# A change to a kernel

A Trainium2 kernel in Tile. Each change is traced through the code before it is run; then its result is given, and at the end why.

## The inputs

From the reference program:

~~~python
D_MODEL = 2048
BATCH = 1
SEQ = 256
DEPTH = 2
N_A_LAYERS = DEPTH // 2
N_B_LAYERS = DEPTH - N_A_LAYERS
EPS = 1e-6
SSM_EXPAND = 2
D_INNER = SSM_EXPAND * D_MODEL
SSM_HEAD_DIM = 64
SSM_HEADS = D_INNER // SSM_HEAD_DIM
SSM_GROUPS = 8
SSM_HEADS_PER_GROUP = SSM_HEADS // SSM_GROUPS
D_STATE = 128
CONV_WIDTH = 4
SSD_CHUNK = 128
D_BC = SSM_GROUPS * D_STATE
D_XBC = D_INNER + 2 * D_BC
D_IN_PROJ = D_INNER + D_XBC + SSM_HEADS
ATT_HEAD_DIM = 128
ATT_HEADS = D_MODEL // ATT_HEAD_DIM
D_ATT = ATT_HEADS * ATT_HEAD_DIM
Q_BLOCK = 128
FFN_MULT_OF = 256
D_FF = -(-8 * D_MODEL // (3 * FFN_MULT_OF)) * FFN_MULT_OF
kernel_name = 'yoco_mamba2_fox_hybrid'
_drawn_inputs = setup_inputs
def setup_inputs(seed: int = 0) -> dict:
    key = jax.random.key(seed)
    ks = jax.random.split(key, 24)
    f32 = jnp.float32
    def nrm(k, shape, scale):
        return jax.random.normal(k, shape, f32) * scale
    def gain(k, shape):
        return 1.0 + 0.02 * jax.random.normal(k, shape, f32)
    x = nrm(ks[0], (BATCH, SEQ, D_MODEL), 1.0)
    a_norm_w = gain(ks[1], (N_A_LAYERS, D_MODEL))
    a_in_proj = nrm(ks[2], (N_A_LAYERS, D_MODEL, D_IN_PROJ), D_MODEL ** -0.5)
    a_conv_w = nrm(ks[3], (N_A_LAYERS, CONV_WIDTH, D_XBC), CONV_WIDTH ** -0.5)
    a_conv_b = nrm(ks[4], (N_A_LAYERS, D_XBC), 0.02)
    dt0 = jnp.exp(jax.random.uniform(ks[5], (N_A_LAYERS, SSM_HEADS), f32, math.log(1e-3), math.log(1e-1)))
    a_dt_bias = dt0 + jnp.log(-jnp.expm1(-dt0))
    a_A_log = jnp.log(jax.random.uniform(ks[6], (N_A_LAYERS, SSM_HEADS), f32, 1.0, 16.0))
    a_D = 1.0 + 0.1 * jax.random.normal(ks[7], (N_A_LAYERS, SSM_HEADS), f32)
    a_gnorm_w = gain(ks[8], (N_A_LAYERS, D_INNER))
    a_out_proj = nrm(ks[9], (N_A_LAYERS, D_INNER, D_MODEL), D_INNER ** -0.5)
    kv_norm_w = gain(ks[10], (D_MODEL,))
    w_kvf = nrm(ks[11], (D_MODEL, 2 * D_ATT + ATT_HEADS), D_MODEL ** -0.5)
    b_f = jax.random.uniform(ks[12], (ATT_HEADS,), f32, 1.0, 4.0)
    k_norm_w = gain(ks[13], (ATT_HEAD_DIM,))
    b_norm_w = gain(ks[14], (N_B_LAYERS, D_MODEL))
    w_q = nrm(ks[15], (N_B_LAYERS, D_MODEL, D_ATT), D_MODEL ** -0.5)
    q_norm_w = gain(ks[16], (N_B_LAYERS, ATT_HEAD_DIM))
    w_o = nrm(ks[17], (N_B_LAYERS, D_ATT, D_MODEL), D_ATT ** -0.5)
    ffn_norm_w = gain(ks[18], (DEPTH, D_MODEL))
    w_gate_up = nrm(ks[19], (DEPTH, D_MODEL, 2 * D_FF), D_MODEL ** -0.5)
    w_down = nrm(ks[20], (DEPTH, D_FF, D_MODEL), D_FF ** -0.5)
    return {'x': x, 'a_norm_w': a_norm_w, 'a_in_proj': a_in_proj, 'a_conv_w': a_conv_w,
            'a_conv_b': a_conv_b, 'a_dt_bias': a_dt_bias, 'a_A_log': a_A_log, 'a_D': a_D,
            'a_gnorm_w': a_gnorm_w, 'a_out_proj': a_out_proj, 'kv_norm_w': kv_norm_w,
            'w_kvf': w_kvf, 'b_f': b_f, 'k_norm_w': k_norm_w, 'b_norm_w': b_norm_w,
            'w_q': w_q, 'q_norm_w': q_norm_w, 'w_o': w_o, 'ffn_norm_w': ffn_norm_w,
            'w_gate_up': w_gate_up, 'w_down': w_down}
def setup_inputs(seed=0):
    import zlib
    import numpy as np
    out = dict(_drawn_inputs(seed))
    spreads = {}
    factors = {'a_gnorm_w': 3.396,
     'kv_norm_w': 8.0,
     'k_norm_w': 8.0,
     'b_norm_w': 8.0,
     'q_norm_w': 8.0,
     'ffn_norm_w': 3.52}
    for name, (base, spread) in spreads.items():
        noise = np.random.default_rng([zlib.crc32(name.encode()), seed]).standard_normal(out[name].shape)
        drawn = base * np.exp(spread * noise) if base else spread * noise
        out[name] = jnp.asarray(drawn.astype(out[name].dtype))
    for name, factor in factors.items():
        out[name] = (out[name] * factor).astype(out[name].dtype)
    return out
~~~

## The kernel

This version passes the check below. Parts that the changes do not touch are left out, as marked.

~~~python
from collections import deque
from contextlib import ExitStack
import concourse.bass as bass
import concourse.tile as tile
from concourse import mybir
from concourse.masks import make_identity, make_upper_triangular
from concourse._compat import with_exitstack
F32 = mybir.dt.float32
F32R = mybir.dt.float32r
AF = mybir.ActivationFunctionType
ALU = mybir.AluOpType
AX = mybir.AxisListType
PSUM = bass.MemoryType.PSUM
DRAM = bass.MemoryType.DRAM
P = 128
T = 256
NT = T // P
DM = 2048
KD = DM // P
NB = 512
DI = 4096
G = 8
NH = 64
HPG = NH // G
HD = 64
DFF = 5632
NFB = DFF // NB
AH = 16
EPS = 1e-6
SCALE = 128.0 ** -0.5
BIG = 1e30
KT = 4
WOUT, DN0, DN1 = (4, 6), (3, 7), (3, 6, 9)
WARM = 9
RAW = 6
SPL = 4
PACE = 8
LAT = 0.4
STEP = 1.3
AHEAD = (4.0, 4.0, 4.0)
C_AN, C_F0, C_KV, C_BN, C_F1 = 0, 16, 32, 48, 64
C_GN = 80
C_QW, C_KW = 112, 113
C_CW = 114
NCOLS = C_CW + 48 * 5
R_DTB, R_AL, R_D, R_BF = 0, 64, 128, 192
NROWS = 208
class Do(tuple):
    def __add__(self, other):
        return Do(tuple(self) + tuple(other))
def E(us):
    return Do((("E", us, None),))
def V(us):
    return Do((("V", us, None),))
def A(us, table=None):
    return Do((("A", us, table),))
def Q(us):
    return Do((("Q", us, None),))
EXP, SILU = "exp", "silu"
SYNC = object()
EVAC = object()
class Task:
    def __init__(self, gen, queue, ready=0.0):
        self.gen, self.queue, self.ready = gen, queue, ready
        self.done, self.evac, self.sync, self.on, self.last = False, False, False, None, "E"
class Flow:
    def __init__(self):
        self.urgent, self.mid, self.lazy = deque(), deque(), deque()
        self.at = {"E": 0.0, "A": 0.0, "V": 0.0, "Q": 0.0}
        self.table, self.current = None, None
    def spawn(self, gen, queue=None):
        q = self.urgent if queue is None else queue
        t = Task(gen, q, max(self.at["E"], self.current.ready if self.current else 0.0))
        q.append(t)
        return t
    def work(self, eng, us, ready=0.0, table=None):
        if table is not None and table != self.table:
            self.table = table
            us += 1.3
        self.at[eng] = max(self.at[eng], ready) + us
        return self.at[eng]
    def advance(self, t):
        outer, self.current = self.current, t
        t.sync = False
        try:
            v = next(t.gen)
            if isinstance(v, Task):
                t.on = v
            elif v is SYNC:
                t.sync = True
            elif v is EVAC:
                t.evac = True
            else:
                for eng, us, table in v:
# ... lines 95 to 99 left out
    def waits(self, t):
        if t.on is not None and t.on.done:
            t.ready = max(t.ready, t.on.ready)
            t.on = None
        return t.on is not None
    def pump(self):
        for q, ahead in ((self.urgent, AHEAD[0]), (self.mid, AHEAD[1]), (self.lazy, AHEAD[2])):
            while q:
                t = q[0]
                now = self.at["E"]
                if t.done:
                    q.popleft()
                elif self.waits(t) or t.ready > now + (-LAT if t.sync else ahead):
                    break
                elif max(self.at["A"], self.at["V"]) > now + ahead:
                    return
                else:
                    self.advance(t)
    def finish_all(self, lazy=True):
        for q in (self.urgent, self.mid, self.lazy) if lazy else (self.urgent, self.mid):
            while q:
                self.finish(q[-1])
                q.popleft()
    def finish(self, t, evac=False):
        while not (t.evac if evac else t.done):
            first = t.queue[0]
            if first.done:
                t.queue.popleft()
            elif self.waits(first):
                self.finish(first.on)
            else:
                self.advance(first)
class Slot:
    def __init__(self, summed=False):
        self.tile, self.task, self.summed, self.sums, self.adder = None, None, summed, None, None
class Unit:
    def __init__(self, blk, kg, src, width, ks, step=2):
        self.blk, self.kg, self.src, self.width, self.ks = blk, kg, src, width, ks
        self.pieces = [list(range(a, min(a + step, len(ks)))) for a in range(0, len(ks), step)]
        self.raw, self.dead = None, False
class Sum:
    def __init__(self, one, other):
        self.one, self.other, self.tile, self.made = one, other, None, False
class Block:
    def __init__(self, xs, done, fills=None, wcol=None):
        self.xs, self.done, self.fills, self.wcol = xs, done, fills, wcol
        self.units, self.ps, self.task, self.after = [], None, None, None
class Cross:
    def __init__(self, left, right, parts, made):
        self.left, self.right, self.parts, self.made, self.ps = left, right, parts, made, {}
        self.order = "fdcaegb" if made else "dgacebf"
class Group:
    def __init__(self, cross, units, x, first, last):
        self.cross, self.units, self.x, self.first, self.last = cross, units, x, first, last
@with_exitstack
def kernel_body(ctx: ExitStack, tc: tile.TileContext, xT_d, x_d, cols_d, rows_d, wdt_d, win_d,
# ... lines 156 to 158 left out
    const = ctx.enter_context(tc.tile_pool(name="const", bufs=1))
    slots = ctx.enter_context(tc.tile_pool(name="slots", bufs=15))
    wraw = ctx.enter_context(tc.tile_pool(name="wraw", bufs=RAW))
    wspl = ctx.enter_context(tc.tile_pool(name="wspl", bufs=SPL))
    work = ctx.enter_context(tc.tile_pool(name="work", bufs=4))
    phase = ctx.enter_context(tc.tile_pool(name="phase", bufs=1))
    small = ctx.enter_context(tc.tile_pool(name="small", bufs=4))
    acc = ctx.enter_context(tc.tile_pool(name="acc", bufs=4, space=PSUM))
    mis = ctx.enter_context(tc.tile_pool(name="mis", bufs=4, space=PSUM))
    dram = ctx.enter_context(tc.tile_pool(name="dram", bufs=1, space=DRAM))
    uid = [0]
    def nm(s):
        uid[0] += 1
        return f"{s}_{uid[0]}"
    def slot(shape, dtype=F32, name="sl"):
        return slots.tile(shape, dtype, tag="slot", name=nm(name))
    def bank(shape):
        return mis.tile(shape, F32, tag="mis", name=nm("mis"))
    def tok(name):
        return work.tile([P, NB], F32, tag="tok", name=nm(name))
    def tiny(width, name):
        return small.tile([P, width], F32, tag=f"{name}{width}", name=nm(name))
    flow = Flow()
    spawn = flow.spawn
    def split_hi(hi, src, scal=None):
        if scal is None:
            nc.scalar.copy(out=hi, in_=src)
        else:
            nc.scalar.activation(hi, src, AF.Copy, scale=scal)
    def split_lo(hi, lo, src, scal=None):
        if scal is None:
            nc.vector.tensor_tensor(out=lo, in0=src, in1=hi.bitcast(F32), op=ALU.subtract)
        else:
            nc.vector.scalar_tensor_tensor(out=lo, in0=src, scalar=scal, in1=hi.bitcast(F32),
                                           op0=ALU.mult, op1=ALU.subtract)
    def split(hi, lo, src, scal=None):
        split_hi(hi, src, scal)
        split_lo(hi, lo, src, scal)
    cols = const.tile([P, NCOLS], F32, name="cols")
    rows = const.tile([P, NROWS], F32, name="rows")
    nc.sync.dma_start(out=cols, in_=cols_d)
    table = const.tile([P, 8], F32, name="table")
    nc.vector.memset(table, 0.0)
    nc.scalar.copy(out=table, in_=table)
    ident = const.tile([P, P], F32, name="ident")
    make_identity(nc, ident)
    triu = const.tile([P, P], F32, name="triu")
    make_upper_triangular(nc, triu)
    ones = const.tile([P, P], F32, name="ones")
    nc.gpsimd.memset(ones, 1.0)
    mhalf = const.tile([P, 4], F32, name="mhalf")
    nc.gpsimd.memset(mhalf, -0.5)
    amask = const.tile([P, 2, P], F32, name="amask")
    nc.gpsimd.memset(amask, 0.0)
    nc.gpsimd.affine_select(out=amask[:, 1, :], in_=amask[:, 1, :], compare_op=ALU.is_ge, fill=-BIG,
                            base=0, pattern=[[-1, P]], channel_multiplier=1)
    h = const.tile([P, NT, DM], F32, name="h")
    def col(i):
        return cols[:, i:i + 1]
    blocks = []
    sums = []
    def halves(b, kg, src, ks):
        w = src.rearrange("p (k n) -> p k n", n=NB)
        return [Unit(b, kg, w[:, 2 * i:2 * i + 2], NB, ks[i]) for i in range(2)]
    def wide(xs, src, done, fills=None, wcol=None):
        b = Block(xs, done, fills, wcol)
        for kg in range(len(xs)):
            b.units += halves(b, kg, src[kg], ([0, 1], [2, 3]))
        blocks.append(b)
    def narrow(xs, src, width, done, wcol=None):
        b = Block(xs, done, None, wcol)
        b.units.append(Unit(b, 0, src, width, list(range(KT * len(xs))), NB // width))
        blocks.append(b)
    def pair(xs, sources, done, fills, crossed, parts, made=False):
        both = [Block(xs, d, f) for d, f in zip(done, fills)]
        x = Cross(*both, parts, made)
        order, rights = [], []
        for kg in range(len(xs)):
            us = [halves(b, kg, src[kg], ([0, 2], [1, 3])) for b, src in zip(both, sources)]
            if kg in crossed:
                if not (made and kg > crossed[0]):
                    order += rights
                    rights = []
                (b11, b21), (b12, b22) = us
                if made:
                    c, a = Sum(b22.src, b12.src), Sum(b22.src, b21.src)
                    sums.extend((c, a))
                    first = {"f": b12, "d": b21, "c": Unit(None, kg, c, NB, [1, 3]),
                             "a": Unit(None, kg, a, NB, [1, 3]), "g": b11}
                else:
                    first = {"d": b21, "g": b11, "+": b22, "f": b12}
                order.append(Group(x, first, xs[kg], kg == crossed[0], kg == crossed[-1]))
            else:
                for b, u in zip(both, us):
                    b.units += u
                order += us[0]
                rights += us[1]
        if made and len(crossed) > 1:
            n = next(i for i in range(len(order) - 1, 0, -1) if isinstance(order[i], Group))
            both[0].after = order.pop(n)
            order.append(both[0].after)
        blocks.append(order + rights)
    def next_sum(n=1):
        for _ in range(n):
            i = next((i for i, v in enumerate(sums) if not v.made), None)
            if i is None:
                return
            for v in sums[i:i + 2]:
                if v.tile is None:
                    v.tile = dram.tile([P, 2, NB], F32, name=nm("wsum"))
                    nc.gpsimd.dma_start(out=v.tile, in_=v.one)
            nc.gpsimd.dma_start(out=sums[i].tile, in_=sums[i].other, accum_op=ALU.add)
            sums[i].made = True
    def slot_of(s):
        t = None
        while t is not s.task:
            t = s.task
            flow.finish(t)
        return s.tile
    def load(u, apart=False, before=None):
        u.raw = wraw.tile([P, len(u.ks), u.width], F32, tag="wraw", name=nm("wraw"))
        src = u.src
        if isinstance(src, Sum):
            while not src.made:
                next_sum()
            src = src.tile
        for js in u.pieces if apart else [range(len(u.ks))]:
            if before is not None:
                before([u.ks[j] for j in js])
            nc.sync.dma_start(out=u.raw[:, js[0]:js[-1] + 1, :], in_=src[:, js[0]:js[-1] + 1, :])
    def split_piece(u, js):
        n = len(js)
        us = n * u.width / 1024
        ready = flow.work("V", 1.14 * us, flow.work("A", 0.95 * us, flow.at["E"]) + LAT)
        raw = u.raw[:, js[0]:js[0] + n, :]
        wcol = u.blk.wcol
        u.dead = js is u.pieces[-1]
        if u.width < NB:
            both = wspl.tile([P, n, 2, u.width], F32R, tag="whi", name=nm("whi"))
            if wcol is not None:
                nc.vector.tensor_tensor(out=raw, in0=raw, op=ALU.mult,
                                        in1=cols[:, wcol + js[0]:wcol + js[0] + n].unsqueeze(2).to_broadcast([P, n, u.width]))
            split(both[:, :, 0, :], both[:, :, 1, :], raw)
            return both, None, ready
        hi = wspl.tile([P, n, u.width], F32R, tag="whi", name=nm("whi"))
        lo = wspl.tile([P, n, u.width], F32R, tag="wlo", name=nm("wlo"))
        if wcol is None:
            split(hi, lo, raw)
        else:
            for i, j in enumerate(js):
                split(hi[:, i, :], lo[:, i, :], raw[:, i, :], col(wcol + u.kg * KT + u.ks[j]))
        return hi, lo, ready
    def split_cross(group, name):
        us = group.units
        def add(out, in0, in1):
            flow.work("V", 1.22, flow.at["E"])
            nc.vector.tensor_tensor(out=us[out].raw, in0=us[in0].raw, in1=us[in1].raw, op=ALU.add)
        if group.cross.made:
            place, dead = {"e": "c", "b": "c"}, {"f": "f", "c": "d", "a": "a", "g": "g", "b": "c"}
            early, late = {}, {"c": ("c", "c", "d"), "e": ("c", "c", "g")}
        else:
            place, dead = {"a": "d", "c": "+", "e": "d", "b": "+"}, {"c": "g", "e": "d", "b": "+", "f": "f"}
            early = {"g": ("+", "f", "+"), "c": ("d", "f", "d")}
            late = {"d": ("d", "d", "+"), "c": ("+", "g", "d")}
        src = us[place.get(name, name)].raw
        hi = wspl.tile([P, 2, NB], F32R, tag="whi", name=nm("whi"))
        lo = wspl.tile([P, 2, NB], F32R, tag="wlo", name=nm("wlo"))
# ... lines 326 to 332 left out
        if name in dead:
            us[dead[name]].dead = True
        return hi, lo, ready
    def cross_step(group, name, parts):
# ... lines 337 to 339 left out
        s = slot_of(act)
        if act.adder is not None:
            flow.finish(act.adder)
        own = {"g": x.left.ps[0], "b": x.left.ps[1], "f": x.right.ps[0]}
        if group.first:
            if name == "d":
                flow.finish_all(False)
            x.ps[name] = own[name] if name in own else bank([P, NB])
        ps = x.ps[name]
        def a_of(part, p):
            if name in "dgb":
                k, t = {"d": (1, 0), "g": (0, 0), "b": (0, 1)}[name]
                return s[:, part, 2 * p + k, t * P:(t + 1) * P]
            return act.sums[:, "acef".index(name), part, p, :]
        for p in range(2):
            xh, xl = a_of(0, p), a_of(1, p)
            nc.tensor.matmul(ps, lhsT=xh, rhs=hi[:, p, :], start=group.first and p == 0 and name not in own, stop=False)
            nc.tensor.matmul(ps, lhsT=xh, rhs=lo[:, p, :], start=False, stop=False)
            stop = name in "gb" and x.left.after is group if name in own else group.last
            nc.tensor.matmul(ps, lhsT=xl, rhs=hi[:, p, :], start=False, stop=stop and p == 1)
        if group.last and name == "e":
            spawn(x.parts(x))
        if name == "b" and x.left.after is group:
            finish_block(x.left)
        flow.work("E", STEP)
        flow.pump()
    def finish_block(b):
        b.task = spawn(b.done(b.ps))
        if b.fills is not None:
            b.fills.task = b.task
    def stream(pre_load, pre_split):
        pieces, units = [], []
        for b in blocks:
            for u in b.units if isinstance(b, Block) else b:
                if isinstance(u, Group):
                    pieces += [(u, n) for n in u.cross.order]
                    units += u.units.values()
                else:
                    pieces += [(u, ks) for ks in u.pieces]
                    units.append(u)
        parts = {}
        loaded, dead = [0], [0]
        def load_on():
            while dead[0] < len(units) and units[dead[0]].dead:
                dead[0] += 1
            while loaded[0] < min(dead[0] + RAW, len(units)):
                i = loaded[0]
                if i in pre_load:
                    pre_load[i]()
                if i % PACE == PACE - 1:
                    next_sum()
                load(units[i], i == 0, load_x0 if i < 2 else None)
                loaded[0] += 1
        def split_to(n):
            for i in range(len(parts), min(n, len(pieces))):
                u, js = pieces[i]
                if i in pre_split:
                    pre_split[i]()
                parts[i] = split_cross(u, js) if isinstance(u, Group) else split_piece(u, js)
                load_on()
        load_on()
        split_to(SPL - 1)
        held = deque()
        for i, (u, ks) in enumerate(pieces):
            split_to(i + SPL)
            if isinstance(u, Group):
                cross_step(u, ks, parts[i])
                continue
            b = u.blk
            nk = KT * len(b.xs)
            hi, lo, ready = parts[i]
            flow.work("E", 0.0, ready)
            if u.width < NB:
                if b.ps is None:
                    b.ps = bank([2 * u.width, T])
                for j, k in enumerate(u.ks[n] for n in ks):
                    both = hi[:, j].rearrange("p a n -> p (a n)")
                    s = slot_of(b.xs[k // KT])
                    nc.tensor.matmul(b.ps, lhsT=both, rhs=s[:, 0, k % KT, :], start=k == 0, stop=False)
                    nc.tensor.matmul(b.ps, lhsT=both, rhs=s[:, 1, k % KT, :], start=False, stop=k == nk - 1)
                flow.work("E", 0.22 * len(ks))
                if ks is u.pieces[-1]:
                    b.task = spawn(b.done(b.ps))
                continue
            if b.ps is None:
                held.append(b)
                if len(held) > 2:
                    flow.finish(held.popleft().task, evac=True)
                b.ps = [acc.tile([P, u.width], F32, tag="acc", name=nm("acc")) for _ in range(NT)]
            last = b.after is None and u is b.units[-1] and ks is u.pieces[-1]
            order = [(j, t) for j in range(len(ks)) for t in range(NT)]
            if last:
                order = [(j, t) for t in range(NT) for j in range(len(ks))]
            for n, (j, t) in enumerate(order):
                k = u.kg * KT + u.ks[ks[j]]
                s = slot_of(b.xs[k // KT])
                xh = s[:, 0, k % KT, t * P:(t + 1) * P]
                xl = s[:, 1, k % KT, t * P:(t + 1) * P]
                nc.tensor.matmul(b.ps[t], lhsT=xh, rhs=hi[:, j, :], start=u is b.units[0] and ks[j] == 0, stop=False)
                nc.tensor.matmul(b.ps[t], lhsT=xh, rhs=lo[:, j, :], start=False, stop=False)
                nc.tensor.matmul(b.ps[t], lhsT=xl, rhs=hi[:, j, :], start=False,
                                 stop=last and j == len(ks) - 1)
                if n % 2 == 1:
                    flow.work("E", STEP)
# ... lines 444 to 447 left out
    def rsqrt_of(ss, n, width):
        ms = tiny(width, "ms")
        nc.vector.tensor_scalar(out=ms, in0=ss, scalar1=1.0 / n, scalar2=EPS, op0=ALU.mult, op1=ALU.add)
        r = tiny(width, "rs")
        nc.gpsimd.tensor_tensor(out=r, in0=ms, in1=mhalf[:, :width], op=ALU.pow)
        return r
    def sumsq(src, out1):
        nc.scalar.activation(tok("junk"), src, AF.Square, accum_out=out1)
    def to_slot(dst, src, wcol):
        s = dst.tile = slot([P, 2, KT, T], F32R, "xT")
        for half in range(2):
# ... lines 459 to 474 left out
            if dst.summed:
                yield from sums_of(dst, half, ps, wcol)
    def sums_of(dst, half, ps, wcol):
        y = tok("y").rearrange("p (f t) -> p f t", t=T)
        for f in range(2):
            nc.scalar.activation(y[:, f], ps[:, f, :], AF.Copy, scale=col(wcol + 2 * half + f))
        yield A(0.9)
        yield from sums_from(dst, half, y)
    def sums_from(dst, half, y):
        if half == 0:
            dst.sums = slot([P, 4, 2, 2, P], F32R, "xS")
        s = tok("xsum").rearrange("p (n t) -> p n t", t=P)
        sub = ALU.subtract
        nc.vector.tensor_tensor(out=s[:, 0], in0=y[:, 1, P:], in1=y[:, 0, P:], op=sub)
        nc.vector.tensor_tensor(out=s[:, 1], in0=y[:, 1, :P], in1=y[:, 1, P:], op=sub)
        nc.vector.tensor_tensor(out=s[:, 2], in0=y[:, 1, :P], in1=s[:, 0], op=sub)
        nc.vector.tensor_tensor(out=s[:, 3], in0=y[:, 0, :P], in1=s[:, 2], op=sub)
        yield V(0.9)
        split(dst.sums[:, :, 0, half, :], dst.sums[:, :, 1, half, :], s)
        yield A(0.6) + V(0.6)
    def add_sums(dst):
        def run():
            if not dst.task.done:
                yield dst.task
            s = dst.tile
            for half in range(2):
                y = tok("y").rearrange("p (f t) -> p f t", t=T)
                part = [s[:, i, 2 * half:2 * half + 2, :].bitcast(F32) for i in range(2)]
                nc.vector.tensor_tensor(out=y, in0=part[0], in1=part[1], op=ALU.add)
                yield V(0.66)
                yield from sums_from(dst, half, y)
        dst.adder = spawn(run(), flow.lazy)
    def h_slot(dst, j, wcol):
        yield from to_slot(dst, lambda t, f: h[:, t, (4 * j + f) * P:(4 * j + f + 1) * P],
                           None if wcol is None else wcol + 4 * j)
    def softplus(v, n):
        tmp = tok("sp")
# ... lines 512 to 514 left out
        yield V(0.15) + A(0.15, EXP)
        nc.vector.tensor_scalar(out=av, in0=u, scalar1=2.0, scalar2=None, op0=ALU.add)
        nc.vector.reciprocal(out=av, in_=av)
        nc.vector.tensor_tensor(out=z, in0=u, in1=av, op=ALU.mult)
# ... lines 519 to 523 left out
        for k in range(m - 1, 0, -1):
            nc.vector.scalar_tensor_tensor(out=q, in0=q, scalar=1.0 / (2 * k + 1), in1=z2, op0=ALU.add, op1=ALU.mult)
            if k % 3 == 0:
                yield V(0.6)
        nc.vector.scalar_tensor_tensor(out=q, in0=q, scalar=1.0, in1=z, op0=ALU.add, op1=ALU.mult)
        nc.vector.tensor_scalar(out=v, in0=v, scalar1=0.0, scalar2=None, op0=ALU.max)
        nc.vector.scalar_tensor_tensor(out=v, in0=q, scalar=2.0, in1=v, op0=ALU.mult, op1=ALU.add)
        yield V(0.6)
    def of_h(j):
        return [[h[:, t, i * NB:(i + 1) * NB] for t in range(NT)] for i in (j, j + 1)]
    def tt(out, in0, in1, op=ALU.add):
        nc.vector.tensor_tensor(out=out, in0=in0, in1=in1, op=op)
        return V(0.66)
    def parts_to_h(j):
        def run(x):
            m, ((l0, l1), (r0, r1)), sub = x.ps, of_h(j), ALU.subtract
            v, w = tok("d"), tok("w")
            nc.scalar.copy(out=v, in_=m["d"])
            yield A(0.48)
            yield tt(l0, l0, v)
            yield tt(v, m["e"], v, sub)
            yield tt(w, m["a"], v)
            yield tt(v, m["c"], v, sub)
            yield tt(r0, r0, w)
            yield tt(w, w, m["c"], sub)
            yield tt(l1, l1, v)
            yield tt(r1, r1, w)
        return run
    def out_stage(xs, w_d, wcol, crossed, summed=()):
        ss = const.tile([P, NT, 4], F32, name=nm("ss"))
        nxt = [Slot(j in summed) for j in range(4)]
        r = [None]
        def done(j):
            def run(ps):
                for t in range(NT):
                    hb = h[:, t, j * NB:(j + 1) * NB]
                    yield tt(hb, hb, ps[t])
                yield EVAC
                nxt[j].task = spawn(take(j), flow.mid)
            return run
        def take(j):
            yield SYNC
            yield from h_slot(nxt[j], j, wcol)
            for t in range(NT):
                sumsq(h[:, t, j * NB:(j + 1) * NB], ss[:, t, j:j + 1])
                yield A(0.6)
            if j == 3:
                tot = tiny(NT, "tot")
                nc.vector.tensor_reduce(out=tot, in_=ss, axis=AX.X, op=ALU.add)
                r[0] = rsqrt_of(tot, DM, NT)
        for j in (0, 2):
            pair(xs, w_d[j:j + 2], (done(j), done(j + 1)), nxt[j:j + 2], crossed, parts_to_h(j))
        return nxt, r
    def ffn_up(xs, r, gu_d, summed):
        acts = [Slot() for _ in range(NFB)]
        sub = ALU.subtract
        def parts(x):
            m = x.ps
            d, v, y, u = (tok(i) for i in ("d", "v", "y", "u"))
            x.part = d, y, v, u
            nc.scalar.copy(out=d, in_=m["d"])
            yield A(0.48)
            yield tt(v, m["e"], d, sub)
            yield tt(y, m["c"], v, sub)
            yield tt(v, m["a"], v)
            yield tt(u, v, m["c"], sub)
        def gate(x, ps):
            for t, g in enumerate(x.part[:2]):
                yield tt(g, ps[t], g)
            yield EVAC
            for t, g in enumerate(x.part[:2]):
                nc.scalar.activation(g, g, AF.Silu, scale=r[0][:, t:t + 1])
                yield A(0.6, SILU)
        def up(x, ps, nb):
            g, s = x.part[:2], x.part[2:]
            for t in range(NT):
                yield tt(s[t], ps[t], s[t])
            yield EVAC
            for t in range(NT):
                nc.vector.scalar_tensor_tensor(out=s[t], in0=s[t], scalar=r[0][:, t:t + 1], in1=g[t], op0=ALU.mult, op1=ALU.mult)
                yield V(0.66)
            yield SYNC
            yield from to_slot(acts[nb], lambda t, f: s[t][:, f * P:(f + 1) * P], None)
            if nb == NFB - 1:
                for kg in summed:
                    add_sums(acts[kg])
        for nb in range(NFB):
            x = [None]
            def took(y, x=x):
                x[0] = y
                return parts(y)
            pair(xs, gu_d[2 * nb:2 * nb + 2], (lambda ps, x=x: gate(x[0], ps), lambda ps, x=x, nb=nb: up(x[0], ps, nb)),
                 (None, acts[nb]), (1, 2) if nb < NFB - 1 else (2,), took, made=True)
        return acts
    ssm = phase.tile([P, 8, NH], F32, tag="c2", name="ssm")
    dt, a_t, acum = ssm[:, 0:2, :], ssm[:, 2:4, :], ssm[:, 4:6, :]
    aneg, ea = ssm[:, 6, :], ssm[:, 7, :]
    acT_d = dram.tile([NH, T], F32, name="acT_d")
    rstd = const.tile([P, NT], F32, name="rstd")
    xs1 = [Slot() for _ in range(4)]
    xraw = [None] * 4
    def load_x(kg):
        if kg % 2 == 0:
            xraw[kg] = slot([P, 2, KT, T], F32, "xraw")
            xraw[kg + 1] = xraw[kg]
        if kg > 0:
            nc.sync.dma_start(out=xraw[kg][:, kg % 2], in_=xT_d[:, kg * KT:(kg + 1) * KT, :])
    def load_x0(ks):
        nc.sync.dma_start(out=xraw[0][:, 0, ks[0]:ks[-1] + 1], in_=xT_d[:, ks[0]:ks[-1] + 1, :])
    def split_x(kg):
        def run():
            s = xs1[kg].tile = slot([P, 2, KT, T], F32R, "xT")
            for k in range(KT):
                split(s[:, 0, k, :], s[:, 1, k, :], xraw[kg][:, kg % 2, k, :], col(C_AN + kg * KT + k))
                yield A(0.4) + V(0.4)
        xs1[kg].task = spawn(run())
        return xs1[kg].task
    def stats():
        sq = [slot([P, 2, KT, T], F32, "sq") for _ in range(2)]
        for kg in range(4):
# ... lines 644 to 646 left out
        for a in range(2):
            nc.vector.tensor_reduce(out=red[:, a], in_=sq[a].rearrange("p g k t -> p t (g k)"), axis=AX.X, op=ALU.add)
            yield V(2.2)
        yield SYNC
        ps = bank([P, NT, 2])
# ... lines 652 to 655 left out
        ms = tiny(NT, "ms")
        nc.vector.tensor_scalar(out=ms, in0=ps[:, :, 0], scalar1=1.0 / DM, scalar2=EPS, op0=ALU.mult, op1=ALU.add)
        nc.gpsimd.tensor_tensor(out=rstd, in0=ms, in1=mhalf[:, :NT], op=ALU.pow)
        yield E(0.5) + V(0.1) + Q(0.96)
    def late_loads():
        nc.sync.dma_start(out=rows, in_=rows_d.partition_broadcast(P))
    x_v = x_d.rearrange("(t p) d -> p t d", p=P)
    def dt_done(psT):
        ps = yield from turn(psT, NH)
        for t in range(NT):
            for part, add in ((0, rows[:, R_DTB:R_DTB + NH]), (1, dt[:, t])):
                nc.vector.scalar_tensor_tensor(out=dt[:, t], in0=ps[:, t, part], scalar=rstd[:, t:t + 1],
                                               in1=add, op0=ALU.mult, op1=ALU.add)
        spawn(decay(), flow.mid)
        yield V(0.3)
    def turn(psT, n):
        raw = tok("nar")
        nc.scalar.copy(out=raw[:2 * n, :T], in_=psT)
        yield A(0.3)
        yield EVAC
        yield SYNC
        ps = bank([P, NT, 2, n])
        for t in range(NT):
            nc.tensor.transpose(ps[:, t].rearrange("p a n -> p (a n)"), raw[:2 * n, t * P:(t + 1) * P],
                                ident[:2 * n, :2 * n])
        yield E(0.2)
        return ps
# ... lines 683 to 736 left out
    btok = phase.tile([P, G, P], F32, tag="c4", name="btok")
    def bc_done(i):
        def run(ps):
            if i % 2 == 0:
                bc[i // 2] = slot([P, G, T], F32, "bc")
            dst = bc[i // 2][:, 4 * (i % 2):4 * (i % 2) + 4, :]
            yield stat[0]
            yield from conv_block(ps, 32 + 4 * i, dst)
            if i < 2:
                spawn(to_btok(i, dst), flow.mid)
        return run
    def to_btok(i, dst):
        yield SYNC
        pb = bank([P, 4, P])
        for f in range(4):
            nc.tensor.transpose(pb[:, f, :], dst[:, f, 0:P], ident)
        yield E(0.43)
        nc.scalar.copy(out=btok[:, 4 * i:4 * i + 4, :], in_=pb)
        yield A(0.5)
    xs_pair = [None] * 4
    def xs_of(g):
        return xs_pair[g // 2][:, g % 2]
    ssd_task = [None] * G
    def x_done(g):
        def run(ps):
            if g % 2 == 0:
                xs_pair[g // 2] = slot([P, 2, NT, NB], F32, "xs")
            xf = slot([P, 4, T], F32, "xf")
            yield from conv_block(ps, 4 * g, xf)
            spawn(x_back(g, xf), flow.mid)
        return run
    def x_back(g, xf):
        xg = xs_of(g)
        yield SYNC
        for t in range(NT):
            pt = bank([P, 4, P])
            for f in range(4):
                nc.tensor.transpose(pt[:, f, :], xf[:, f, t * P:(t + 1) * P], ident)
            yield E(0.43)
            nc.scalar.copy(out=xg[:, t], in_=pt.rearrange("p f q -> p (f q)"))
            yield A(0.5)
        ssd_task[g] = spawn(ssd(g), flow.lazy)
    def by_head(ap):
        return ap.rearrange("p (h d) -> p h d", d=HD)
    def per_head(ap):
        return ap.unsqueeze(2).to_broadcast([P, HPG, HD])
    def ssd(g):
# ... lines 784 to 802 left out
        cbm = phase.tile([P, NT, P], F32, tag="c15", name=nm("cbm"), bufs=4)
        nc.vector.tensor_tensor(out=cbm, in0=pc, in1=triu.unsqueeze(1).to_broadcast([P, NT, P]), op=ALU.mult)
        yield V(0.33)
        flow.current.ready = max(flow.current.ready, loaded)
# ... lines 807 to 829 left out
        for c in range(NT):
# ... lines 831 to 834 left out
            yield E(1.7)
            nc.vector.tensor_tensor(out=xg[:, c], in0=xg[:, c], in1=py, op=ALU.add)
            yield V(0.6)
        po = bank([P, NB])
        nc.tensor.matmul(po, lhsT=ct[:, P:T], rhs=x2[:, 2], start=True, stop=True)
        yield E(0.85)
        yo = x2[:, 0]
        nc.vector.tensor_tensor(out=by_head(yo), in0=by_head(po), in1=per_head(ea[:, hs]), op=ALU.mult)
        yield V(0.6)
        nc.vector.tensor_tensor(out=xg[:, 1], in0=xg[:, 1], in1=yo, op=ALU.add)
        yield V(0.6)
    ys = [Slot() for _ in range(G)]
    def z_done(g):
        def run(ps):
            if g >= 2:
                yield ys[g - 2].task
            zs = []
            for t in range(NT):
                z = tok("zs")
                nc.scalar.activation(z, ps[t], AF.Silu, scale=rstd[:, t:t + 1])
                zs.append(z)
                yield A(0.57, SILU)
            ys[g].task = spawn(gate_y(g, zs), flow.mid)
            if g == G - 1:
                for kg in WOUT:
                    add_sums(ys[kg])
        return run
    def gate_y(g, zs):
        yield ssd_task[g if g < 5 else G - 1]
        xg = xs_of(g)
        ssg = tiny(NT, "ssg")
        for t in range(NT):
            nc.vector.tensor_tensor(out=xg[:, t], in0=xg[:, t], in1=zs[t], op=ALU.mult)
            yield V(0.6)
        for t in range(NT):
            nc.scalar.activation(zs[t], xg[:, t], AF.Square, accum_out=ssg[:, t:t + 1])
            yield A(0.6)
        rg = rsqrt_of(ssg, NB, NT)
        yield V(0.08) + Q(0.96)
        for t in range(NT):
            nc.scalar.activation(xg[:, t], xg[:, t], AF.Copy, scale=rg[:, t:t + 1])
            yield A(0.6)
        yield SYNC
        yield from to_slot(ys[g], lambda t, f: xg[:, t, f * P:(f + 1) * P], C_GN + 4 * g)
    def load_h():
        for t in range(NT):
            nc.sync.dma_start(out=h[:, t], in_=x_v[:, t])
    for i in range(2):
        wide(xs1, win_d[i], bc_done(i))
    narrow(xs1, wdt_d, NH, dt_done)
    for i in range(2, 4):
        wide(xs1, win_d[i], bc_done(i))
    for g in range(G):
        wide(xs1, win_d[4 + g], x_done(g))
    for g in range(G):
        wide(xs1, win_d[12 + g], z_done(g))
    xs2, r2 = out_stage(ys, wout_d, C_F0, WOUT, summed=(1, 2))
    act0 = ffn_up(xs2, r2, gu0_d, DN0)
    xsq, r3 = out_stage(act0, dn0_d, None, DN0)
    qT, kT, cub, oT = [None] * 2, [None] * 2, [None] * 2, [Slot() for _ in range(4)]
    at = {}
    def qk_done(j, wc, dst):
        def run(ps):
            if dst is qT and j == 0:
                r3sq = at["r3sq"] = phase.tile([P, NT], F32, tag="r3sq", name="r3sq")
                nc.vector.tensor_tensor(out=r3sq, in0=r3[0], in1=r3[0], op=ALU.mult)
                at["r3"] = phase.tile([P, NT], F32, tag="r3", name="r3")
                nc.vector.tensor_copy(out=at["r3"], in_=r3[0])
            if j % 2 == 0:
                dst[j // 2] = slot([P, 8, T], F32, "qkT")
            rr, r3sq = at["r3"], at["r3sq"]
            sqs = []
            for t in range(NT):
                sq = tok("sq")
                nc.scalar.activation(sq, ps[t], AF.Square)
                sqs.append(sq)
                yield A(0.48)
            rs = []
            for t in range(NT):
                s4 = tiny(4, "s")
                nc.vector.tensor_reduce(out=s4, in_=sqs[t].rearrange("p (h d) -> p h d", d=P), axis=AX.X, op=ALU.add)
                nc.vector.tensor_scalar(out=s4, in0=s4, scalar1=r3sq[:, t:t + 1], scalar2=None, op0=ALU.mult)
                rs.append(rsqrt_of(s4, P, 4))
                yield V(0.85) + Q(0.96)
            for t in range(NT):
                nc.vector.tensor_scalar(out=rs[t], in0=rs[t], scalar1=rr[:, t:t + 1], scalar2=None, op0=ALU.mult)
                nc.vector.tensor_tensor(out=sqs[t].rearrange("p (h d) -> p h d", d=P),
                                        in0=ps[t].rearrange("p (h d) -> p h d", d=P),
                                        in1=rs[t].unsqueeze(2).to_broadcast([P, 4, P]), op=ALU.mult)
                yield V(0.75)
            yield EVAC
            yield SYNC
            for t in range(NT):
                pt = bank([P, 4, P])
                for f in range(4):
                    nc.tensor.transpose(pt[:, f, :], sqs[t][:, f * P:(f + 1) * P], ident)
                yield E(0.43)
                nc.scalar.activation(dst[j // 2][:, 4 * (j % 2):4 * (j % 2) + 4, t * P:(t + 1) * P], pt, AF.Copy,
                                     scale=col(wc))
                yield A(0.57)
            if dst is kT:
                at["k", j].done, at["k", j].ready = True, flow.current.ready
            if dst is kT and j == 0:
                for i in (0, 2):
                    at["sm", i] = spawn(softmax(i), flow.lazy)
        return run
    def f_done(psT):
        ps = yield from turn(psT, AH)
        lf = phase.tile([P, NT, AH], F32, tag="lf", name="lf")
        cum = at["cum"] = phase.tile([P, NT, AH], F32, tag="cum", name="cum")
        for t in range(NT):
            for part, add in ((0, rows[:, R_BF:R_BF + AH]), (1, lf[:, t])):
                nc.vector.scalar_tensor_tensor(out=lf[:, t], in0=ps[:, t, part], scalar=at["r3"][:, t:t + 1],
                                               in1=add, op0=ALU.mult, op1=ALU.add)
        spawn(gates(lf, cum), flow.mid)
        yield V(0.2)
    def gates(lf, cum):
# ... lines 952 to 968 left out
        cuT_d = dram.tile([AH, T], F32, name="cuT_d")
# ... lines 970 to 974 left out
    PARTS = ((0, slice(0, P)), (1, slice(P, 3 * P)))
    def softmax(h0):
# ... lines 977 to 979 left out
        if h0 == 0:
            at["cm"] = phase.tile([P, 2, 3 * P], F32, tag="c4", name="cm")
# ... lines 982 to 1012 left out
        for hh in heads:
# ... lines 1014 to 1017 left out
            at["pT", hh] = phase.tile([P, 3, P], F32, tag="c15", name=nm("pT"), bufs=4)
            nc.scalar.copy(out=at["pT", hh], in_=pp[hh])
            yield A(0.37)
    def v_done(j):
        def run(ps):
            v = slot([P, NT, NB], F32, "v")
            for t in range(NT):
                nc.scalar.activation(v[:, t], ps[t], AF.Copy, scale=at["r3"][:, t:t + 1])
                yield A(0.57)
            oT[j].task = spawn(values(j, v), flow.mid)
            if j == 2:
                add_sums(oT[j])
        return run
    def values(j, v):
        s = oT[j].tile = slot([P, 2, KT, T], F32R, "oT")
        yield SYNC
        for i in range(4):
            hh = 4 * j + i
            yield at["sm", hh - hh % 2]
            yield SYNC
            pT = at["pT", hh]
            po = bank([P, T])
            vs = [v[:, t, i * P:(i + 1) * P] for t in range(NT)]
            nc.tensor.matmul(po[:, 0:P], lhsT=vs[0], rhs=pT[:, 0, :], start=True, stop=True)
            nc.tensor.matmul(po[:, P:T], lhsT=vs[0], rhs=pT[:, 1, :], start=True, stop=False)
            nc.tensor.matmul(po[:, P:T], lhsT=vs[1], rhs=pT[:, 2, :], start=False, stop=True)
            if hh % 2 == 1 and hh + 3 < AH:
                at["sm", hh + 3] = spawn(softmax(hh + 3), flow.lazy)
            yield E(0.64)
            split(s[:, 0, i, :], s[:, 1, i, :], po)
            yield A(0.4) + V(0.4)
    for j in range(4):
        at["k", j] = Task(None, None)
    for j in range(4):
        wide(xsq, wq_d[j], qk_done(j, C_QW, qT), wcol=C_BN)
    narrow(xsq, wf_d, AH, f_done, C_KV)
    for kind, j in ("k0", "v0", "k1", "v1", "k2", "k3", "v2", "v3"):
        j = int(j)
        if kind == "k":
            wide(xsq, wk_d[j], qk_done(j, C_KW, kT), wcol=C_KV)
        else:
            wide(xsq, wv_d[j], v_done(j), wcol=C_KV)
    xs4, r4 = out_stage(oT, wo_d, C_F1, (2,), summed=(1, 2))
    act1 = ffn_up(xs4, r4, gu1_d, DN1)
    out_v = out_d.rearrange("(t p) d -> p t d", p=P)
    def final(j):
        def run(ps):
            cs = slice(j * NB, (j + 1) * NB)
            for t in range(NT):
                nc.vector.tensor_tensor(out=h[:, t, cs], in0=h[:, t, cs], in1=ps[t], op=ALU.add)
                nc.sync.dma_start(out=out_v[:, t, cs], in_=h[:, t, cs])
                yield V(0.6)
        return run
    for j in (0, 2):
        pair(act1, dn1_d[j:j + 2], (final(j), final(j + 1)), (None, None), DN1, parts_to_h(j))
    pre_load = {2 * i: (lambda i=i: load_x(i)) for i in range(4)}
    pre_load[10] = late_loads
    pre_load[24] = load_h
    pre_split = {0: lambda: flow.advance(split_x(0)), 1: lambda: flow.advance(xs1[0].task),
                 2: lambda: flow.finish(xs1[0].task)}
    for i in range(1, 4):
        pre_split[2 * i + 1] = lambda i=i: flow.finish(split_x(i))
    pre_split[8] = lambda: stat.append(spawn(stats()))
    blocks[0].units[0].pieces = [[0], [1]]
    warm = bank([P, P])
    for _ in range(WARM):
        nc.tensor.matmul(warm, lhsT=ident, rhs=ident, start=True, stop=True)
    stream(pre_load, pre_split)
PAIRED = (0, 2, 1, 3)
def _blocks(w, order=(0, 1, 2, 3)):
    import numpy as np
    k, n = w.shape
    w = w.reshape(k // 512, KT, P, n // NB, NB)[:, order]
    return np.ascontiguousarray(w.transpose(3, 0, 2, 1, 4)).reshape(n // NB, k // 512, P, KT * NB)
def _narrow(w):
    import numpy as np
    k, n = w.shape
    return np.ascontiguousarray(w.reshape(k // P, P, n).transpose(1, 0, 2))
def _cols(v):
    return v.reshape(-1, P).T
def _layout(i):
# ... lines 1099 to 1109 left out
    def gu(w):
        g, u = _blocks(w[:, :DFF], PAIRED), _blocks(w[:, DFF:], PAIRED)
        return np.stack([g, u], axis=1).reshape(2 * NFB, 4, P, KT * NB)
    kvf = i["w_kvf"]
    return {
# ... lines 1115 to 1131 left out
def kernel(**inputs):
# ... lines 1133 to 1139 left out
    for name, a in _layout(inputs).items():
        a = _np.ascontiguousarray(a)
        arrays[f"in_{name}_dram"] = a
        args.append(nc.dram_tensor(f"in_{name}_dram", a.shape, _mybir.dt.from_np(a.dtype), kind="ExternalInput").ap())
    args.append(nc.dram_tensor("out_0_dram", (T, DM), _mybir.dt.float32, kind="ExternalOutput").ap())
# ... lines 1145 to 1149 left out
~~~

## The check

Each version is built for the chip and then run in the instruction-level simulator with its race detector on. The run must end, and the outputs must be finite and agree with the reference within bounds. A version can fail by a data race, a semaphore race, a deadlock, NaN or inf, wrong values, a read of memory that it has not written, or a refusal by the build. The simulator fills memory that was never written with NaN and refuses most reads of bytes that still belong to an earlier tile. Tile gives a tile its slot at its first write; tiles of one tag take their slots in the order in which the code first writes them, while other ready work may be reordered; a deadlock over slots is found when the kernel is built.

## Change 1, to the kernel above

~~~diff
--- before.py
+++ after.py
@@ -34,7 +34,7 @@
 WARM = 9
 RAW = 6
 SPL = 4
-PACE = 8
+PACE = (224, 6, 12)
 LAT = 0.4
 STEP = 1.3
 AHEAD = (4.0, 4.0, 4.0)
@@ -258,17 +258,15 @@
             both[0].after = order.pop(n)
             order.append(both[0].after)
         blocks.append(order + rights)
-    def next_sum(n=1):
-        for _ in range(n):
-            i = next((i for i, v in enumerate(sums) if not v.made), None)
-            if i is None:
-                return
-            for v in sums[i:i + 2]:
-                if v.tile is None:
-                    v.tile = dram.tile([P, 2, NB], F32, name=nm("wsum"))
-                    nc.gpsimd.dma_start(out=v.tile, in_=v.one)
-            nc.gpsimd.dma_start(out=sums[i].tile, in_=sums[i].other, accum_op=ALU.add)
-            sums[i].made = True
+    def next_sum():
+        new = next((v for v in sums if v.tile is None), None)
+        old = next((v for v in sums if v.tile is not None and not v.made), None)
+        if new is not None:
+            new.tile = dram.tile([P, 2, NB], F32, name=nm("wsum"))
+            nc.sync.dma_start(out=new.tile, in_=new.one)
+        if old is not None:
+            nc.gpsimd.dma_start(out=old.tile, in_=old.other, accum_op=ALU.add)
+            old.made = True
     def slot_of(s):
         t = None
         while t is not s.task:
@@ -386,7 +384,8 @@
                 i = loaded[0]
                 if i in pre_load:
                     pre_load[i]()
-                if i % PACE == PACE - 1:
+                pace = PACE[1] if i < PACE[0] else PACE[2]
+                if i % pace == pace - 1:
                     next_sum()
                 load(units[i], i == 0, load_x0 if i < 2 else None)
                 loaded[0] += 1
@@ -549,7 +548,7 @@
             yield tt(l1, l1, v)
             yield tt(r1, r1, w)
         return run
-    def out_stage(xs, w_d, wcol, crossed, summed=()):
+    def out_stage(xs, w_d, wcol, crossed, summed=(), later=()):
         ss = const.tile([P, NT, 4], F32, name=nm("ss"))
         nxt = [Slot(j in summed) for j in range(4)]
         r = [None]
@@ -571,6 +570,8 @@
                 tot = tiny(NT, "tot")
                 nc.vector.tensor_reduce(out=tot, in_=ss, axis=AX.X, op=ALU.add)
                 r[0] = rsqrt_of(tot, DM, NT)
+                for kg in later:
+                    add_sums(nxt[kg])
         for j in (0, 2):
             pair(xs, w_d[j:j + 2], (done(j), done(j + 1)), nxt[j:j + 2], crossed, parts_to_h(j))
         return nxt, r
@@ -585,12 +586,15 @@
             yield A(0.48)
             yield tt(v, m["e"], d, sub)
             yield tt(y, m["c"], v, sub)
+        def parts_of_up(x):
+            m, v, u = x.ps, *x.part[2:]
             yield tt(v, m["a"], v)
             yield tt(u, v, m["c"], sub)
         def gate(x, ps):
             for t, g in enumerate(x.part[:2]):
                 yield tt(g, ps[t], g)
             yield EVAC
+            yield from parts_of_up(x)
             for t, g in enumerate(x.part[:2]):
                 nc.scalar.activation(g, g, AF.Silu, scale=r[0][:, t:t + 1])
                 yield A(0.6, SILU)
@@ -611,9 +615,11 @@
             x = [None]
             def took(y, x=x):
                 x[0] = y
+                if xs[1].adder is not None:
+                    flow.finish(xs[1].adder)
                 return parts(y)
             pair(xs, gu_d[2 * nb:2 * nb + 2], (lambda ps, x=x: gate(x[0], ps), lambda ps, x=x, nb=nb: up(x[0], ps, nb)),
-                 (None, acts[nb]), (1, 2) if nb < NFB - 1 else (2,), took, made=True)
+                 (None, acts[nb]), (1, 2) if 0 < nb < NFB - 1 else (2,), took, made=True)
         return acts
     ssm = phase.tile([P, 8, NH], F32, tag="c2", name="ssm")
     dt, a_t, acum = ssm[:, 0:2, :], ssm[:, 2:4, :], ssm[:, 4:6, :]
@@ -888,7 +894,7 @@
         wide(xs1, win_d[4 + g], x_done(g))
     for g in range(G):
         wide(xs1, win_d[12 + g], z_done(g))
-    xs2, r2 = out_stage(ys, wout_d, C_F0, WOUT, summed=(1, 2))
+    xs2, r2 = out_stage(ys, wout_d, C_F0, WOUT, summed=(2,), later=(1,))
     act0 = ffn_up(xs2, r2, gu0_d, DN0)
     xsq, r3 = out_stage(act0, dn0_d, None, DN0)
     qT, kT, cub, oT = [None] * 2, [None] * 2, [None] * 2, [Slot() for _ in range(4)]
@@ -1057,7 +1063,7 @@
             wide(xsq, wk_d[j], qk_done(j, C_KW, kT), wcol=C_KV)
         else:
             wide(xsq, wv_d[j], v_done(j), wcol=C_KV)
-    xs4, r4 = out_stage(oT, wo_d, C_F1, (2,), summed=(1, 2))
+    xs4, r4 = out_stage(oT, wo_d, C_F1, (2,), summed=(2,), later=(1,))
     act1 = ffn_up(xs4, r4, gu1_d, DN1)
     out_v = out_d.rearrange("(t p) d -> p t d", p=P)
     def final(j):
~~~

### Trace

1. Hunks in order.
 - `PACE` becomes a tuple (224, 6, 12).
 - `next_sum` is rewritten: at most one copy into a fresh `wsum` DRAM tile on the sync queue, and one accumulate on the gpsimd queue.
 - The pacing test in `load_on` follows the tuple.
 - `out_stage` gains `later`, and `take(3)` calls `add_sums(nxt[kg])` for it.
 - `ffn_up.parts` loses its last two vector operations. `parts_of_up` runs them inside `gate` after `EVAC`. Tag `tok` (4 buffers) and `mis` banks a and c are touched.
 - `took` finishes `xs[1].adder`.
 - nb = 0 crosses only kg 2.
 - Both feeding calls use `summed=(2,), later=(1,)`, so the xS tile of kg 1 moves to an adder.

2. Pace. i = 5, 11, ..., 221 gives 37 calls, then 227, 239 and so on. The only printed use of `PACE` is the changed one. `PACE[0]`, `[1]` and `[2]` are all integers, so indexing is sound.

3. `next_sum`, run by hand.
 - Call 1: `new` = sums[0], and `old` is None because no tile exists yet. Sum 0 is copied.
 - Call 2: both lookups precede any action, so `new` = sums[1] and `old` = sums[0]. Copy 1 is issued, then sum 0 is accumulated and marked made.
 - Middle call n: copy n-1, accumulate n-2.
 - Final calls: `new` is None and the remaining `old` is made.
 
 Could `while not src.made` in `load` spin? Each call creates the oldest missing tile or makes the oldest copied one, so any sum is reached in a finite number of calls. The list holds 2 + 9·4 + 2 = 40 sums per FFN, 80 in all.

4. Does the copy order before the accumulate, now that they are on different queues? The Trainium skill's DMA page says issue order is no substitute for a wait between two such DMAs and that another write to the same bytes that lands between an accumulate's read and its write is lost; completion of the first must be waited for. Both name the same `wsum` tile: `out=new.tile`, later `out=old.tile` with `accum_op`. Tile records this write after write and emits the semaphore wait, as it does for the load that reads `src.tile`. The inputs are external weights that nothing writes. Different sums have different tiles.

 Legality: the plain fp32 copy is allowed on SP, and the accumulate stays on gpsimd as that page requires. Can sync waiting on gpsimd form a cycle? The load follows the accumulate in code, and the accumulate needs only an earlier copy, so every edge points backward.

5. nb = 0 with crossed `(2,)`. Order: left kg0, left kg1, right kg0 and kg1, the group, left kg3, right kg3. Since `len(crossed) > 1` is false, `both[0].after` stays None and the left finishes on its ordinary last unit. Own banks `x.left.ps[0]`, `[1]` and `x.right.ps[0]` exist because both blocks began with kg0. Start flags remain with kg0, while the group's own-bank matmuls have start false. The last group step in own banks has stop false because `x.left.after is group` is false, and kg3 supplies stop. The left block's units are kg0, kg1 and kg3, so contraction k covers each kg once, with kg2 in the cross. The group's activation is `xs[2]`, which remains in `summed`, so its `sums` are made by `to_slot`.

6. kg 1 sums. nb = 1 is the first pair to cross kg 1. Is `xs[1].adder` set by then, and already in `took` at nb = 0? At nb = 0, name `d` runs `flow.finish_all(False)`: the urgent queue empties first, which runs `done(3)` and spawns its `take`, then mid empties. `take(3)` therefore reaches `add_sums(nxt[1])` before `e`, where `took` is called. `finish(xs[1].adder)` then completes it on the lazy queue. Inside, `dst.task` of kg 1 is done. `add_sums` reads hi plus lo of the xT tile, which already carries the norm gain, so `sums_from` receives the same scaled values that `sums_of` gave, up to the split's rounding. `cross_step` also finishes `act.adder`, which closes the read of unset `sums`.

7. `tok` slots. First writes are now d, v, y in `parts`, and u in `gate`. A foreign pair of tiles between y and u is the danger: the adder's `y` would take slot four, and `xsum` would wait for d, whose last read in `up` follows u. At nb = 0 this adder is the one candidate, and `took` drains it before `parts` is spawned. Mid was drained at `d`. At nb = 1..10 the adder is done, and older `up` tasks were drained at the same `d`. The act adders are spawned only by the last nb's `up`, after d, v, y and u have their last reads except the s reads in `to_slot`, which already precede the spawn. The earlier adders on ys, act0 and oT are finished by the cross steps that consume them. No foreign tile remains there.

8. Values in the moved code. `x.part = d, y, v, u`, so `x.part[2:]` is v, u, matching `m, v, u = x.ps, *x.part[2:]`. `parts`: v = e − d, y = c − v. `gate`: d and y get the left banks added, then v = a + v and u = v − c. y read v before v was overwritten, as earlier. `gate` follows `parts` on the urgent FIFO, and `up` follows `gate`, so u is written before `up` reads `s[t]`. Each moved vector operation has one PSUM input and one SBUF input, which the Trainium skill's PSUM page permits.

9. `mis` banks. Banks a and c now live until `gate`. Does a new bank need theirs before that? Between `e` and `gate` only own-bank steps and ordinary units run; the drained mid queue offers no transposes, and adders take no bank. For nb = 1..9, `b` of the last group spawns `gate` directly. The next pair's `d` calls `finish_all(False)` before `bank`, so in code order a and c have their last reads before the next allocation. The `to_slot` of `up` comes after `gate`. `EVAC` earlier than the moved lines only says the acc banks are consumed, which the two `tt(g, ps[t], g)` before it show.

10. Slots of tag `slot`. During out_stage, 8 ys + 2 sums + 2 new xT = 12, where one xS stood as well. Taking xS of kg 1 after `take(3)` falls after all matmuls on ys. In the FFN: 4 xT + 2 xS + acts 0..8 = 15. acts[9] is written during nb = 10, when kg 1's sums have had their last use at nb = 9, because nb = 10 crosses only kg 2. The count closes at 15.

11. Raw tiles: a made group loads f, d, c, a, g, five of `RAW` = 6. nb = 0 has the same shape as nb = 10, whose loads precede or follow single units in the same order. Parts of `split_cross` and `stream` are left out and not judged.

12. Weighing. No certain fault was found. The riskiest access is the first write of u in `gate`, with three token slots held; it is closed by `flow.finish(xs[1].adder)` in `took` together with `finish_all(False)` at `d`. Second is the accumulate behind a copy from another queue, closed by the shared tracked tile. The remaining doubt is a slot deadlock through unseen lines. The forecast is that the version passes.

Verdict before the run: it passes the check (chance of passing: 87 in 100).

### Result

The version passed the check. It also gave the right result on a Trainium2 chip.

## Why change 1 passed

A near version deadlocked:

~~~text
DeadlockException: Deadlock detected!
Tile xsum_1146_6266 (needed by I-6267, InstTensorTensor from kernel.py::487) is waiting for a slot of tag 'tok' of pool 'work' (bufs=4); all of that tag's slots are held by d_1135_6225, v_1136_6226, y_1137_6227, y_1145_6264.
Tile wraw_1149_6275 (needed by I-6276, InstDMACopy from kernel.py::286) is waiting for a slot of tag 'wraw' of pool 'wraw' (bufs=6); all of that tag's slots are held by wraw_1123_6183, wraw_1124_6185, wraw_1130_6204, wraw_1134_6217, wraw_1141_6236, wraw_1144_6248.
[cut]
~~~

From that version to this one:

~~~diff
--- before.py
+++ after.py
@@ -616,4 +616,6 @@
             def took(y, x=x):
                 x[0] = y
+                if xs[1].adder is not None:
+                    flow.finish(xs[1].adder)
                 return parts(y)
             pair(xs, gu_d[2 * nb:2 * nb + 2], (lambda ps, x=x: gate(x[0], ps), lambda ps, x=x, nb=nb: up(x[0], ps, nb)),
~~~

The easiest place to break was tag `tok` (4 buffers) at the first FFN pair. The change moves `tt(u, v, m["c"], sub)` from `parts` into `gate`, so `parts` leaves d, v and y written and one buffer for u. The change also makes the kg 1 sums a lazy task, whose `add_sums` writes a `tok` y and whose `sums_from` writes a `tok` xsum.

`flow.finish(xs[1].adder)` in `took` keeps this right. It runs when `spawn(x.parts(x))` evaluates its argument, before `parts` starts. `take(3)` has already set the adder, because `flow.finish_all(False)` at step `d` drains urgent and mid; lazy is not drained there.

The near version lacks only that line and the `if` that guards it. Its message names the four holders d, v, y and the adder's y, with xsum waiting. By the check's stated rule, tiles of one tag are first written in code order, so u stands behind xsum. `up` reads d, v and y last, and writes y's product into u; the adder's y cannot go until `sums_from` has read it. That closes the cycle: `up` overwrites v only after `tt(u, v, m["c"], sub)` has read it, d's product reads that new v and y's product reads u, so none of d, v and y can go before u is written. The rest of the message is cut; the full `wraw` is likely a consequence.

The trace in hindsight. The forecast was right. Step 7 decided it: it predicted that the adder's y would take slot four and xsum would wait for d, as the near version's message shows, and named the line that prevents it. Step 6 supplied the needed order. Recounted: 37 early calls, 40 sums per FFN and 80 in all, 15 `slot` buffers. Step 6 leans on the left-out end of `stream` for when `done(3)` is spawned; step 11 leaves the left-out parts of `split_cross` and `stream` unjudged. The result settles step 12's doubt about a slot deadlock, since the build ended. The chip run gave the right result.

To carry over. When a tile's first write is moved to a later task, list every lazy task that can write tiles of the same tag in the gap, count them against the tag's buffers, and find the line that finishes those tasks before the first of the group is written.
